# A conditioned transformer stack with attention, expert routing and MLP layers

A Trainium2 kernel in Tile, and a series of changes to it. Each change is traced through the code, then its result is given.

The kernel runs 256 tokens of width 1024 through a mixing layer, sixteen routed experts, and later gated, attention and MLP layers. Weights arrive by DMA in ring tiles; `split_next` cuts those named in `chunks` into chunks and makes a rounded part `wh` on ScalarE and a remainder `wl` on VectorE or GpSimd, and TensorE sums three products per chunk in PSUM. `chunk` hands the chunks out in list order, splits some ahead, and at each call runs one entry of `slow`, if there is one, and all of `later`, which hold deferred work such as emptying PSUM banks. In the mixing layer `fill` advances generators in `fillers`, first in, first out, so that projections are traced between attention steps. Pools with a fixed number of slots per tag, together with tracked reads and writes of each tile, order the engines.

## The inputs

The reference program's inputs, by name, type and shape:

~~~text
x: float32 [1, 256, 1024]
c: float32 [1, 1024]
ada_w: float32 [1, 1024, 6144]
ada_b: float32 [1, 6144]
norm_mix_w: float32 [1, 1024]
norm_ffn_w: float32 [1, 1024]
w_in: float32 [1, 1024, 5376]
q_norm_w: float32 [1, 64]
k_norm_w: float32 [1, 64]
hg_lower_bounds: float32 [1, 2, 512]
hg_norm_w: float32 [1, 128]
w_branch_att: float32 [1, 512, 1024]
w_branch_hg: float32 [1, 512, 1024]
w_out: float32 [1, 1024, 1024]
w_router: float32 [1, 1024, 16]
w_exp_gate: float32 [1, 16, 1024, 2048]
w_exp_up: float32 [1, 16, 1024, 2048]
w_exp_down: float32 [1, 16, 2048, 1024]
norm_g_2: float32 [2, 4, 1024]
a_w_in_2: float32 [1, 1024, 2048]
a_ln_g_2: float32 [1, 1024]
a_ln_b_2: float32 [1, 1024]
a_w_s_2: float32 [1, 8, 128, 128]
a_b_s_2: float32 [1, 8, 128]
a_w_out_2: float32 [1, 1024, 1024]
kv_norm_g_2: float32 [1024]
w_k_2: float32 [1024, 1024]
w_v_2: float32 [1024, 1024]
b_w_q_2: float32 [1, 1024, 1024]
b_rel_bias_2: float32 [1, 16, 513]
b_w_o_2: float32 [1, 1024, 1024]
w_up_2: float32 [2, 1024, 4096]
w_down_2: float32 [2, 4096, 1024]
~~~

## The kernel

This version passes the check below. Parts that the changes do not touch are left out, as marked.

~~~python
from contextlib import ExitStack
import concourse.bass as bass
import concourse.tile as tile
from concourse import mybir
from concourse._compat import with_exitstack
F32 = mybir.dt.float32
F32R = mybir.dt.float32r
I32 = mybir.dt.int32
BF16 = mybir.dt.bfloat16
U8 = mybir.dt.uint8
AF = mybir.ActivationFunctionType
ALU = mybir.AluOpType
AX = mybir.AxisListType
PSUM = bass.MemoryType.PSUM
DBG = {}
T = 256
D = 1024
NE = 16
CAP = 32
NH = 16
NW = 8
NR_LO = 3
@with_exitstack
def tile_kernel(ctx: ExitStack, tc: tile.TileContext, x, c, ada_w, ada_b, norm_mix_w, norm_ffn_w, w_in,
# ... lines 25 to 28 left out
    nc = tc.nc
    ctx.enter_context(tc.manual_schedule())
    V, S, G, P = nc.vector, nc.scalar, nc.gpsimd, nc.tensor
    def dbg(name, ap):
        if name in DBG:
            nc.sync.dma_start(DBG[name], ap)
    def dram(t, off, ap):
        return bass.AP(tensor=t.tensor, offset=t.offset + off, ap=ap)
    ring_lo = ctx.enter_context(tc.tile_pool(name="ring_lo", bufs=1))
    ring = [ring_lo.tile([128, 4096], F32, name=f"ring{i}") for i in range(NR_LO)]
    const = ctx.enter_context(tc.tile_pool(name="const", bufs=1))
    small = ctx.enter_context(tc.tile_pool(name="small", bufs=4))
    hi = ExitStack()
    loads = []
    def add(name, dst, src, parts=1):
        loads.append((name, dst, src, parts))
    def kj(t, n_total, k0, n0, nk, nn, off=0):
        return dram(t, off + k0 * n_total + n0, [[8 * n_total, 128], [n_total, nk], [1, nn]])
    def km(t, n_total, m0, n0, nm, nn, off=0):
        return dram(t, off + (m0 * 128) * n_total + n0, [[n_total, 128], [128 * n_total, nm], [1, nn]])
    def add_ada(i):
        for h in range(2):
            add(f"ada{i}", (4, 1024), kj(ada_w, 6144, 4 * h, 1024 * i, 4, 1024))
    chunks = []
    def cut(name, kind, n=4):
        for q in range(n):
            chunks.append((name, q, n, kind))
# ... lines 56 to 79 left out
    FF = 2048
    for e in range(NE):
# ... lines 82 to 84 left out
        for cc in range(4):
            add(f"ed{e}", (4, D), dram(w_exp_down, (e * FF + cc * 512) * D, [[4 * D, 128], [D, 4], [1, D]]),
                4 if (e, cc) == (NE - 1, 3) else 1)
    n_ab = len(loads)
    def add_cols(name, t, n_total, n0, off=0, lead=False):
        for h in range(2):
            add(name, (8, 512), km(t, n_total, 0, n0 + 512 * h, 8, 512, off=off))
            cut(name, "rows" if lead and h == 0 else "cols")
    def add_rows(name, t, r0, off=0, n_total=D, n0=0):
        for h in range(2):
            add(name, (4, 1024), km(t, n_total, r0 // 128 + 4 * h, n0, 4, 1024, off=off),
                4 if (name, h) == ("a_v", 0) else 1)
            cut(name, "rows")
    add_rows("a_v", a_w_in_2, 0, n_total=2048, n0=1024)
    add_cols("a_u", a_w_in_2, 2048, 0)
    add_rows("a_o", a_w_out_2, 0)
# ... lines 101 to 142 left out
    def more():
        i = len(ring)
        p = hi.enter_context(tc.tile_pool(name=f"ring_hi{i}", bufs=1, side="right"))
        ring.append(p.tile([128, 4096], F32, name=f"ring{i}"))
        return i
    def widen(n):
        for _ in range(n):
            free.append(more())
        issue()
# ... lines 152 to 154 left out
    def release(i):
        free.append(i)
        issue()
# ... lines 158 to 163 left out
    AHEAD = 3
    def split_next(E=V):
        i = len(wq)
        name, q, n, kind = chunks[i]
        pool = pWs[0] if i < n_a else pWs[1 + (i - n_a) % NW // (NW // 2)]
        wh = pool.tile([128, 1024], F32R, name="wh")
        wl = pool.tile([128, 1024], F32R, name="wl")
        if q == 0:
            open_tile.append(take(name))
        w = open_tile[0][1]
        a, b = w.shape[1:]
        if kind == "rows":
            w = w[:, q * a // n:(q + 1) * a // n].rearrange("p a b -> p (a b)")
        else:
            w = w[:, :, q * b // n:(q + 1) * b // n]
            wh = wh.rearrange("p (a b) -> p a b", a=a)
            wl = wl.rearrange("p (a b) -> p a b", a=a)
        S.copy(wh, w)
        E.tensor_tensor(out=wl, in0=w, in1=wh, op=ALU.subtract)
        if q == n - 1:
            done(open_tile.pop(0)[0])
        wq.append((wh, wl))
    def ahead(n):
        while len(wq) < min(cur[0] + n, len(chunks)):
            split_next()
    def chunk(name, n=None):
        i = cur[0]
        assert chunks[i][0] == name
        n = 1 + ((AHEAD if cur[0] >= n_a else 2) if n is None else n)
        ahead(n if i >= n_a else min(n, n_a - i))
        if slow:
            slow.pop(0)()
        while later:
            later.pop(0)()
        cur[0] += 1
        r = wq[i]
        wq[i] = None
        return r
# ... lines 202 to 208 left out
    def rows_mm(o, w, a, k, tk, start, stop):
        for i, (s, x_) in enumerate(((0, w[0]), (0, w[1]), (1, w[0]))):
            P.matmul(o, lhsT=a[:, s, k, tk], rhs=x_, start=(start and i == 0), stop=(stop and i == 2))
    ccol = const.tile([128, 8], F32, name="ccol")
    nf = const.tile([128, 8], F32, name="nf")
    nc.sync.dma_start(ccol, dram(c, 0, [[8, 128], [1, 8]]))
    xt = const.tile([128, 2, D], F32, name="xt")
# ... lines 216 to 235 left out
    grow = const.tile([40, 128], F32, name="grow")
    gcol = const.tile([128, 5, 8], F32, name="gcol")
    eps = const.tile([128, 2], F32, name="eps")
    zero = const.tile([128, 1], F32, name="zero")
# ... lines 240 to 242 left out
    A = ExitStack()
    pa = A.enter_context(tc.tile_pool(name="pa", bufs=1))
    warm = const.tile([128, 2], F32, name="warm")
    cact = pa.tile([128, 8, 36], F32, name="cact")
# ... lines 247 to 249 left out
    pini = ini.enter_context(tc.tile_pool(name="pini", bufs=1))
    jp = pini.tile([128, 128], I32, name="jp")
    G.iota(jp, pattern=[[1, 128]], base=0, channel_multiplier=0)
    pp = pini.tile([128, 128], I32, name="pp")
    G.iota(pp, pattern=[[0, 128]], base=0, channel_multiplier=1)
    xor = pini.tile([128, 128], I32, name="xor")
    V.tensor_tensor(out=xor, in0=jp, in1=pp, op=ALU.bitwise_xor)
    ident = const.tile([128, 128], F32, name="ident")
    V.tensor_scalar(ident, xor, 0.0, None, op0=ALU.is_equal)
    anti = const.tile([128, 128], F32, name="anti")
    V.tensor_scalar(anti, xor, 127.0, None, op0=ALU.is_equal)
    pick = const.tile([128, 4], F32, name="pick")
    V.tensor_scalar(pp[:, 0:4], pp[:, 0:4], 31, None, op0=ALU.bitwise_and)
    V.tensor_tensor(out=pick, in0=pp[:, 0:4], in1=jp[:, 0:4], op=ALU.is_equal)
    masks = pa.tile([128, 7, 128], U8, name="masks")
# ... lines 265 to 267 left out
    aff = const.tile([128, 2, NE], F32, name="aff")
    slot = const.tile([128, 2, NE], F32, name="slot")
    mc = const.tile([128, 2, 8], F32, name="mc")
    g2b = const.tile([128, D], F32, name="g2b")
    iota32 = const.tile([128, 32], F32, name="iota32")
    G.iota(iota32, pattern=[[1, 32]], base=1, channel_multiplier=0, allow_small_or_imprecise_dtypes=True)
    brow = pa.tile([128, D], F32, name="brow", tag="scr")[:32, :128]
# ... lines 275 to 278 left out
    def rstd_of(ss, n, k, e=0):
        r = small.tile([128, k], F32, name="rstd", tag=f"rstd{k}")
        S.activation(r, ss, AF.Sqrt, bias=eps[:, e:e + 1], scale=1.0 / n)
        V.reciprocal(r, r)
        return r
    M = ExitStack()
    pl = M.enter_context(tc.tile_pool(name="pl", bufs=1))
    WA = ExitStack()
    pWs.append(WA.enter_context(tc.tile_pool(name="pWa", bufs=3)))
    L = ExitStack()
    pd = L.enter_context(tc.tile_pool(name="pd", bufs=1))
    AT = ExitStack()
    pt = AT.enter_context(tc.tile_pool(name="pt", bufs=2))
    pss = ExitStack()
    pst = pss.enter_context(tc.tile_pool(name="pst", bufs=2, space=PSUM))
    psk = ExitStack()
    ps = psk.enter_context(tc.tile_pool(name="ps", bufs=6, space=PSUM))
    def bank(name="bk"):
        return ps.tile([128, 512], F32, name=name, tag="bk")
    def two(o):
        return o.rearrange("p (m t) -> p m t", m=2)
    def tok(t):
        return slice(t * 128, t * 128 + 128)
# ... lines 302 to 311 left out
    def ada_unit(i):
        if slow:
            slow.pop(0)()
        while later:
            later.pop(0)()
        b = ada_mm(i, i - 2)
        def evac():
            for n in range(2):
                V.tensor_tensor(out=mods[:, 512 * n:512 * n + 512], in0=b[n], in1=mods[:, 512 * n:512 * n + 512],
                                op=ALU.add)
        later.append(evac)
        yield
    def bcast(row, n):
        o = bank("bc")
        P.matmul(o, lhsT=pick[:, row:row + 1].to_broadcast([128, 128]), rhs=mods[:, n * 512:n * 512 + 512],
                 start=True, stop=True)
        return o
# ... lines 329 to 335 left out
    sc1 = pd.tile([128, 8], F32, name="sc1")
    sh1 = pd.tile([128, 8], F32, name="sh1")
    ss0 = small.tile([128, 2], F32, name="ss", tag="ss")
    xn = pt.tile([128, 2, D], F32, name="xn", tag="big8", bufs=1)
# ... lines 340 to 346 left out
    mods = pa.tile([128, D], F32, name="mods")
    G.memset(mods, 0.0)
    G.dma_start(mods[0:4], dram(ada_b, 2 * D, [[D, 4], [1, D]]))
    lmx = pd.tile([128, 8], F32, name="lmx")
    lsum = pd.tile([128, 8], F32, name="lsum")
    lb = pd.tile([128, 8], F32, name="lb")
    lbc = pd.tile([128, 8], F32, name="lbc")
    hT = pl.tile([128, 2, 8, T], F32R, name="hT", tag="hT")
    h32 = pt.tile([128, 512], F32, name="h32", tag="xq", bufs=1).rearrange("p (j t) -> p j t", j=2)
    ada_bank = [None] * 8
    mrow = pa.tile([128, 4, T], F32, name="mrow", tag="q0")
    xT = [None] * 4
    ws0 = [None] * 8
    def load(n):
        o = bank("load")
        for _ in range(n):
            P.matmul(o[:, :288], lhsT=ident, rhs=cact.rearrange("p k n -> p (k n)"), start=True, stop=True)
    load(5)
    bcol = pst.tile([128, 32], F32, name="bcol", tag="tr")
    def x_turn(j2):
        tr = pst.tile([128, 2, T], F32, name="trh", tag="tr")
# ... lines 368 to 392 left out
    def win_high(j):
        ws0[j] = [pWs[0].tile([128, 1024], F32R, name=n) for n in ("wh", "wl")]
# ... lines 395 to 397 left out
    ssq = small.tile([128, 2, 10], F32, name="ssq", tag="ssq", bufs=1)
    rq = small.tile([128, 2, 10], F32, name="rq", tag="rq", bufs=1)
# ... lines 400 to 408 left out
    bias = pd.tile([128, 32], F32, name="bias")
# ... lines 410 to 416 left out
    rc = pt.tile([128, 2, 32], F32, name="rc", bufs=1)
    rs = pt.tile([128, 2, 32], F32, name="rs", bufs=1)
    nw = pt.tile([128, 2, 64], F32, name="nw", bufs=1)
    bq = [bank("q") for _ in range(2)]
    for j in range(8):
# ... lines 422 to 436 left out
        else:
            ahead(2)
            for t in range(2):
                squares(bq[t], pa.tile([128, D], F32, name="sq", tag="scr")[:, :512], ssq[:, t, 0:8])
# ... lines 441 to 474 left out
        if j == 5:
            free.append(2)
            issue()
    def cols_unit(name, evac):
        for m in range(4):
            w = chunk(name)
            if m % 2 == 0:
                o = two(bank(name))
            cols_mm(o[:, m % 2], w, hT)
            if m % 2:
                later.append(lambda q=m // 2, o=o: evac(q, o))
            yield
    def rows_unit(name, nn, evac, own=False):
        o = [(pst.tile([128, 512], F32, name=name, tag="tr") if own else bank(name))[:, :nn] for _ in range(2)]
        n = 1024 // nn
        for k in range(8):
            if k % n == 0:
                w = chunk(name)
            i = k % n
            for t in range(2):
                rows_mm(o[t], [x_[:, i * nn:i * nn + nn] for x_ in w], hT, k, tok(t), k == 0, k == 7)
            if k == 7:
                for t in range(2):
                    later.append(lambda t=t: evac(t, o[t]))
            if i == n - 1:
                yield
    wr = pa.tile([128, 8, NE], F32, name="wr")
    hgw = pd.tile([128, 128], F32, name="hgw")
    rt = pt.tile([128, 2, 2, 2, 64], F32, name="rt", bufs=1)
# ... lines 504 to 511 left out
    def norm_rope(src, nh, s, t, r, dst):
        n = nh * 64
        hold_ = []
        def turn_():
            xq = pt.tile([128, 512], F32, name="xq", tag="xq", bufs=1)
# ... lines 517 to 519 left out
            sq = pa.tile([128, D], F32, name="sq", tag="scr")
# ... lines 521 to 537 left out
    qT = pt.tile([128, 4, T], F32, name="qT", bufs=1)
    kT = pt.tile([128, T], F32, name="kT", bufs=1)
    vtok = pt.tile([128, 2, 128], F32, name="vtok", bufs=1)
    qr = pt.tile([128, 2, 8, 64], F32, name="qr", tag="big8", bufs=1)
    kr = pt.tile([128, 2, 2, 64], F32, name="kr", bufs=1)
# ... lines 543 to 545 left out
    def evac_kv(t, o):
        ok[t] = o
        squares(o[:, 0:128], kr[:, t].rearrange("p h f -> p (h f)"), ssq[:, t, 8:10])
        S.copy(vtok[:, t], o[:, 128:256])
        if t == 1:
            slow.append(lambda: head_rstd(slice(8, 10)))
            for t in range(2):
                norm_rope(ok[t][:, 0:128], 2, 1, t, rq[:, t, 8:10], kr[:, t])
                a, b = slow.pop(), slow.pop()
                slow.append(lambda a=a, b=b: (b(), a()))
    qq = pd.tile([128, 2, 4, T], F32, name="qq", tag="qq")
    q0 = pa.tile([128, 4, T], F32, name="q0", tag="q0")
    hv = pd.tile([128, 2, 512], F32, name="hv", tag="hv")
    hgate = pd.tile([128, 2, 512], F32, name="hgate", tag="hgate")
# ... lines 560 to 562 left out
    ks = pd.tile([128, 4, T], F32, name="ks", tag="ks")
    def evac_z(d, q, o):
        f2, k2 = ff[:, d, 2 * q:2 * q + 2], kk[:, d, 2 * q:2 * q + 2]
        S.activation(f2, o, AF.Sigmoid)
        S.activation(k2, o, AF.Sigmoid, scale=-1.0)
        for m in range(2):
            i = d * 4 + 2 * q + m
            G.tensor_scalar(f2[:, m], f2[:, m], lbc[:, i:i + 1], lb[:, i:i + 1], op0=ALU.mult, op1=ALU.add)
            G.tensor_scalar(k2[:, m], k2[:, m], lbc[:, i:i + 1], None, op0=ALU.mult)
        G.tensor_scalar(f2, f2, 1e-6, None, op0=ALU.max)
# ... lines 573 to 580 left out
    def evac_copy(dst, t, o):
        (S.copy if t else V.tensor_copy)(dst[:, t], o)
    fillers = []
    def fill(n=1):
        while n and fillers:
            if next(fillers[0], "end") == "end":
                fillers.pop(0)
            else:
                n -= 1
    def drain():
        while later:
            later.pop(0)()
        while slow:
            slow.pop(0)()
    later.append(lambda: evac_z(0, 0, bz[0]))
    slow.insert(1, lambda: evac_z(0, 1, bz[1]))
    fillers += [rows_unit("kv", 256, evac_kv, True), cols_unit("zb", lambda q, o: evac_z(1, q, o)),
                cols_unit("hq", evac_hq), ada_unit(2), rows_unit("hv", 512, lambda t, o: evac_copy(hv, t, o)),
                ada_unit(3), rows_unit("hgate", 512, lambda t, o: evac_copy(hgate, t, o))]
    fill(2 + 4 + 1)
    G.dma_start(wr, dram(w_router, 0, [[8 * NE, 128], [NE, 8], [1, NE]]))
    G.dma_start(hgw, dram(hg_norm_w, 0, [[0, 128], [1, 128]]))
    for i in range(4):
        G.dma_start(grow[8 * i:8 * i + 8], dram(norm_g_2, 2 * i * D, [[128, 8], [1, 128]]))
    G.dma_start(grow[32:40], dram(kv_norm_g_2, 0, [[128, 8], [1, 128]]))
    for m in (0, 1, 2, 4, 3):
        tr = pst.tile([128, 2, 128], F32, name="trq", tag="tr")
        for t in range(2):
            src = qr[:, t, 2 * m:2 * m + 2] if m < 4 else kr[:, t]
            P.transpose(tr[:, t], src.rearrange("p h f -> p (h f)"), ident)
        (S.copy if m % 2 else V.tensor_copy)(qT[:, m] if m < 4 else kT, tr.rearrange("p t i -> p (t i)"))
        fill(m != 3)
    drain()
    oT = pl.tile([128, 2, 4, T], F32R, name="oT", tag="oT")
    prs = pt.tile([128, 2, 2, 2, T], F32, name="prs", tag="big8", bufs=1)
# ... lines 616 to 622 left out
    def softmax(m, sb):
        pr = prs[:, m % 2]
        nm = small.tile([128, 2, 2], F32, name="nm", tag="nms", bufs=2)
        sm = small.tile([128, 2, 2], F32, name="sm", tag="sms", bufs=2)
# ... lines 627 to 640 left out
    def weights_t(m):
        pT = []
        for s in range(2):
            tr = pst.tile([128, 2, T], F32, name="trp", tag="tr")
            for t in range(2):
                for kt in range(2):
                    P.transpose(tr[:, kt, tok(t)], prs[:, m % 2, s, t, kt * 128:kt * 128 + 128], ident)
            p_ = pt.tile([128, 2, T], F32, name="pT", tag="pT", bufs=2)
            (S.copy if s else V.tensor_copy)(p_, tr)
            pT.append(p_)
        return pT, tr
    def mix_values(m, pT, o):
        o = o.rearrange("p a b -> p (a b)")
        for kt in range(2):
            for s in range(2):
                P.matmul(o[s * 64:s * 64 + 64, :T], lhsT=vtok[:, kt, s * 64:s * 64 + 64],
                         rhs=pT[s][:, kt], start=(kt == 0), stop=(kt == 1))
        S.copy(oT[:, 0, m], o[:, :T])
        V.tensor_tensor(out=oT[:, 1, m], in0=o[:, :T], in1=oT[:, 0, m], op=ALU.subtract)
# ... lines 660 to 673 left out
    pv = L.enter_context(tc.tile_pool(name="pv", bufs=1))
    i_gm, gm = reserve()
    mg, sg = (gm[:, i].rearrange("p (m t) -> p m t", t=T) for i in range(2))
    def evac_gate(dst, h, q, o):
        S.activation(dst[:, 4 * h + 2 * q:4 * h + 2 * q + 2], o, AF.Sigmoid)
    def branch(name, src, evac):
        for m2 in range(4):
            w = chunk(name)
            o = two(bank(name))
            for m in range(2):
                cols_mm(o[:, m], w, src, 128 * m, 4)
            later.append(lambda m2=m2, o=o: evac(slice(2 * m2, 2 * m2 + 2), o))
            yield
    def evac_ba(ms, o):
        V.tensor_tensor(out=mg[:, ms], in0=o, in1=mg[:, ms], op=ALU.mult)
    wrg = pa.tile([128, 8, NE], F32, name="wrg")
    lcs = pa.tile([128, NE], F32, name="lcs")
    def modulation():
        mcol = pst.tile([128, 8, 2], F32, name="mcol", tag="tr")
        for j in range(8):
            P.matmul(mcol[:, j], lhsT=mods[:, j::8], rhs=pick[:, 1:3], start=True, stop=True)
        V.tensor_copy(mc[:, 0], mcol[:, :, 0])
        V.scalar_tensor_tensor(mc[:, 1], mcol[:, :, 1], 1.0, nf, op0=ALU.add, op1=ALU.mult)
        V.tensor_tensor(out=wrg, in0=wr, in1=mc[:, 1].unsqueeze(2).to_broadcast([128, 8, NE]), op=ALU.mult)
        yield
    def shifted():
        lc = bank("lc")[:, :NE]
        for j in range(8):
            P.matmul(lc, lhsT=mc[:, 0, j:j + 1].to_broadcast([128, 128]), rhs=wr[:, j], start=(j == 0), stop=(j == 7))
        V.tensor_copy(lcs, lc)
    def evac_hgate():
        for t in range(2):
            s_ = pv.tile([128, 512], F32, name="s_", tag="s_")
            S.activation(s_, hgate[:, t], AF.Sigmoid)
            G.tensor_tensor(out=hgate[:, t], in0=hgate[:, t], in1=s_, op=ALU.mult)
            hv_ = hgate[:, t].rearrange("p (h f) -> p h f", f=128)
            G.tensor_tensor(out=hv_, in0=hv_, in1=hgw.unsqueeze(1).to_broadcast([128, 4, 128]), op=ALU.mult)
    fillers += [cols_unit("ga0", lambda q, o: evac_gate(mg, 0, q, o)), ada_unit(4),
                cols_unit("ga1", lambda q, o: evac_gate(mg, 1, q, o)), branch("wba", oT, evac_ba), ada_unit(5)]
    fillers += [cols_unit("gh0", lambda q, o: evac_gate(sg, 0, q, o)), modulation(),
                cols_unit("gh1", lambda q, o: evac_gate(sg, 1, q, o))]
    atd = pv.tile([128, 2, 4, 128], F32, name="atd", tag="atd")
    ato = pv.tile([128, 2, 4, 128], F32, name="ato", tag="ato")
    def at(a, h, t):
        return a[:, h, tok(t)]
    def level_mm(kop, qop):
# ... lines 720 to 725 left out
        return os
    os = level_mm(lambda h, t: at(ks, h, t), lambda h, t: at(q0, h, t))
    for t in range(2):
        V.tensor_tensor(out=atd[:, t], in0=os[t].rearrange("p (h i) -> p h i", h=4),
# ... lines 730 to 738 left out
    def even_odd(w):
        kx = pa.tile([128, 4, T], F32, name="kx", tag="scr")
# ... lines 741 to 743 left out
    for lvl in range(7):
# ... lines 745 to 760 left out
        for t in range(2):
            V.copy_predicated(atd[:, t], masks[:, lvl].unsqueeze(1).to_broadcast([128, 4, 128]),
                              os[t].rearrange("p (h i) -> p h i", h=4))
        fill(3)
# ... lines 765 to 767 left out
    for b in range(2):
        o = bank("lv")
        for h in range(4):
            P.matmul(o[:, h * 128:h * 128 + 128], lhsT=at(kk[:, b], h, b), rhs=at(qq[:, 1 - b], h, 1 - b),
                     start=True, stop=True)
        S.copy(ato[:, b], o.rearrange("p (h i) -> p h i", h=4))
    release(i_kf)
    dbg("atd", atd)
    ohT = pl.tile([128, 2, 4, T], F32R, name="ohT", tag="oT")
    rstd_of(eps, 1, 2)
    ogo = []
    for it in range(2):
        o = bank("go")
        for h in range(4):
            hs = slice(h * 128, h * 128 + 128)
            P.matmul(o[:, hs], lhsT=atd[:, it, h], rhs=hv[:, it, hs], start=True, stop=False)
            P.matmul(o[:, hs], lhsT=ato[:, 1 - it, h], rhs=hv[:, 1 - it, hs], start=False, stop=True)
        ogo.append(o)
    on = pd.tile([128, 2, 512], F32, name="on", tag="ks")
    ssg = small.tile([128, 2, 4], F32, name="ssg", tag="ssg")
    rg = small.tile([128, 2, 4], F32, name="rg", tag="rg")
# ... lines 789 to 800 left out
    g1b = pa.tile([128, D], F32, name="g1b", tag="q0")
    for n in range(2):
        S.copy(g1b[:, n * 512:n * 512 + 512], bcast(0, n))
    for it in range(2):
        tr = pst.tile([128, 4, 128], F32, name="trg", tag="tr")
        for h in range(4):
            P.transpose(tr[:, h], on[:, it, h * 128:h * 128 + 128], ident)
        S.copy(ohT[:, 0, :, tok(it)], tr)
        V.tensor_tensor(out=ohT[:, 1, :, tok(it)], in0=tr, in1=ohT[:, 0, :, tok(it)], op=ALU.subtract)
    shifted()
    L.close()
    widen(2)
    mp = pl.tile([128, 2, 8, T], F32R, name="mp", tag="hT")
    def evac_bh(ms, o):
        V.tensor_tensor(out=sg[:, ms], in0=o, in1=sg[:, ms], op=ALU.mult)
        G.tensor_tensor(out=mg[:, ms], in0=mg[:, ms], in1=sg[:, ms], op=ALU.add)
        def parts():
            S.copy(mp[:, 0, ms], mg[:, ms])
            V.tensor_tensor(out=mp[:, 1, ms], in0=mg[:, ms], in1=mp[:, 0, ms], op=ALU.subtract)
        slow.append(parts)
    fillers.append(branch("wbh", ohT, evac_bh))
    fill(5)
    acc = [[bank("mix") for _ in range(2)] for _ in range(2)]
    ws = []
    def part(t, n, ks_):
        for k in ks_:
            rows_mm(acc[t][n], [x_[:, n * 512:n * 512 + 512] for x_ in ws[k]], mp, k, tok(t), k == 0, k == 7)
    def residual(t, n):
        ns = slice(n * 512, n * 512 + 512)
        V.tensor_tensor(out=acc[t][n], in0=acc[t][n], in1=g1b[:, ns], op=ALU.mult)
        V.tensor_tensor(out=xt[:, t, ns], in0=xt[:, t, ns], in1=acc[t][n], op=ALU.add)
# ... lines 832 to 839 left out
    x1T = pl.tile([128, 8, T], F32, name="x1T", tag="oT")
    lo = pst.tile([128, 2, NE], F32, name="lo", tag="tr")
    ss1 = small.tile([128, 2], F32, name="ss", tag="ss")
    def turn(t):
        sq = pa.tile([128, D], F32, name="sq", tag="scr")
        S.activation(sq, xt[:, t], AF.Square, accum_out=ss1[:, t:t + 1])
        for j in range(8):
            P.transpose(acc[t][j // 4][:, (j % 4) * 128:(j % 4) * 128 + 128], xt[:, t, j::8], ident)
        for n in range(2):
            (V.tensor_copy if t and not n else S.copy)(x1T[:, 4 * n:4 * n + 4, tok(t)],
                                             acc[t][n].rearrange("p (j t) -> p j t", j=4))
    def logits(t):
        for j in range(8):
            P.matmul(lo[:, t], lhsT=x1T[:, j, tok(t)], rhs=wrg[:, j], start=(j == 0), stop=(j == 7))
# ... lines 854 to 857 left out
    part(1, 0, (6, 7))
    turn(0)
    residual(1, 0)
    part(1, 1, (6, 7))
    logits(0)
    WA.close()
    widen(1)
    residual(1, 1)
    turn(1)
    load(1)
    logits(1)
    gb = [bcast(3, n) for n in range(2)]
    M.close()
    widen(2)
    tk = pa.tile([128, 4, T], F32, name="tk", tag="q0")
    ones, eq, pq, wk = (tk[:NE, i] for i in range(4))
    G.memset(ones, 1.0)
    r1 = rstd_of(ss1, D, 2)
    r1 = [r1[:, t:t + 1] for t in range(2)]
    dbg("x1", xt)
    nm = small.tile([128, 2], F32, name="nm", tag="nm", bufs=1)
    sm = small.tile([128, 2], F32, name="sm", tag="sm", bufs=1)
    for t in range(2):
        V.scalar_tensor_tensor(aff[:, t], lo[:, t], r1[t], lcs, op0=ALU.mult, op1=ALU.add)
    V.tensor_reduce(nm, aff, axis=AX.X, op=ALU.max)
    V.tensor_scalar(nm, nm, -1.0, None, op0=ALU.mult)
    for t in range(2):
        S.activation(aff[:, t], aff[:, t], AF.Exp, bias=nm[:, t:t + 1], accum_out=sm[:, t:t + 1])
    V.reciprocal(sm, sm)
    for t in range(2):
        V.tensor_scalar(aff[:, t], aff[:, t], sm[:, t:t + 1], None, op0=ALU.mult)
    dbg("aff", aff)
    for n in range(2):
        S.copy(g2b[:, n * 512:n * 512 + 512], gb[n])
    ta = pst.tile([NE, T], F32, name="ta", tag="tr")
    for t in range(2):
        P.transpose(ta[:, tok(t)], aff[:, t], ident)
    mx = small.tile([NE, 8], F32, name="mx", tag="mx", bufs=1)
    for r in range(4):
# ... lines 897 to 900 left out
    V.tensor_tensor(out=pq, in0=pq, in1=eq, op=ALU.mult)
    psk.close()
    B = ExitStack()
    psy = B.enter_context(tc.tile_pool(name="psy", bufs=1, space=PSUM))
    psb = B.enter_context(tc.tile_pool(name="psb", bufs=2, space=PSUM))
    y = [[psy.tile([128, 512], F32, name=f"y{t}{n}") for n in range(2)] for t in range(2)]
    def carry(t, n):
        P.matmul(y[t][n], lhsT=ident, rhs=xt[:, t, n * 512:n * 512 + 512], start=True, stop=False)
    carry(0, 0)
    carry(0, 1)
    carry(1, 0)
    tb = pst.tile([128, 2, NE], F32, name="tb", tag="tr")
    for t in range(2):
        P.transpose(tb[:, t], pq[:, tok(t)], ident[:NE, :NE])
    carry(1, 1)
    V.tensor_copy(slot, tb)
    dbg("slot1", slot)
    A.close()
    pb = B.enter_context(tc.tile_pool(name="pb", bufs=1))
    nbank = [0]
    def bank(name="bk"):
        nbank[0] += 1
        if nbank[0] % 2:
            return psb.tile([128, 512], F32, name=name, tag="bk")
        return pst.tile([128, 512], F32, name=name, tag="tr")
    xe = {}
    def gather(eg):
        oh = pb.tile([128, 2, 4, CAP], F32, name="oh", tag="oh")
# ... lines 929 to 935 left out
        t_ = pb.tile([128, 8, 128], F32, name="xe", tag="xe")
# ... lines 937 to 951 left out
    for e in range(NE):
        X = xe[e // 4]
        es = slice((e % 4) * 32, (e % 4) * 32 + 32)
        mw = pb.tile([128, T], F32, name="mw", tag="mw")
        wo = pb.tile([128, 2, 4, CAP], F32, name="wo", tag="wo")
# ... lines 957 to 964 left out
        for nm in ("eg", "eu"):
# ... lines 966 to 974 left out
            if nm == "eg":
                gs = pb.tile([128, 512], F32, name="gs", tag="gs")
# ... lines 977 to 981 left out
        hT_ = pb.tile([128, 4, 128], F32, name="hTe", tag="hTe")
# ... lines 983 to 991 left out
        ds_ = [gs, pb.tile([128, 512], F32, name="ds", tag="ds")]
        for n in range(2):
            V.tensor_tensor(out=ds_[n], in0=dn[n], in1=g2b[:, n * 512:n * 512 + 512], op=ALU.mult)
        if e == NE - 1:
            hi.close()
            for i in range(2):
                pWs.append(ctx.enter_context(tc.tile_pool(name=f"pW{i}", bufs=NW // 2, side="right")))
            split_next()
            split_next(G)
        for t in range(2):
            for n in range(2):
                P.matmul(y[t][n], lhsT=mw[:, t * 128:t * 128 + 128], rhs=ds_[n], start=False, stop=(e == NE - 1))
        if e == 1:
            o = bank("gc")
            P.transpose(o[:, 0:40], grow, ident[:40, :40])
            V.tensor_copy(gcol.rearrange("p a b -> p (a b)"), o[:, 0:40])
        if e % 4 == 3 and e < NE - 1:
            gather(e // 4 + 1)
    for t in range(2):
        V.tensor_copy(xt[:, t, 0:512], y[t][0])
        S.copy(xt[:, t, 512:1024], y[t][1])
    B.close()
    pss.close()
    split_next()
    dbg("x2", xt)
    if "x2" in DBG:
        return
    C = ExitStack()
    pc = C.enter_context(tc.tile_pool(name="pc", bufs=1))
    pn = C.enter_context(tc.tile_pool(name="pn", bufs=2))
    psa = C.enter_context(tc.tile_pool(name="psa", bufs=1, space=PSUM))
    ps = C.enter_context(tc.tile_pool(name="psc", bufs=4, space=PSUM))
    acc = [[psa.tile([128, 512], F32, name=f"acc{t}{n}") for n in range(2)] for t in range(2)]
    def bank(name="bk"):
        return ps.tile([128, 512], F32, name=name, tag="bk")
    def gvec(t, off):
        g = pn.tile([128, D], F32, name="gv", tag="gv")
        G.dma_start(g, dram(t, off, [[0, 128], [1, D]]))
        return g
    def pair(name):
        return pn.tile([128, 2, 8, T], F32R, name=name, tag="hn")
    def turn(t):
        for j in range(8):
            P.transpose(acc[t][j // 4][:, (j % 4) * 128:(j % 4) * 128 + 128], xt[:, t, j * 128:j * 128 + 128], ident)
    def turned(t, k, h):
        if k == 4:
            e = 255 - t * 128
            sl = slice(e, e - 128 if e > 128 else None, -1)
        else:
            sl = slice(t * 128, t * 128 + 128)
        for j in range(8):
            S.activation(h[:, 0, j, sl], acc[t][j // 4][:, (j % 4) * 128:(j % 4) * 128 + 128], AF.Copy,
                         scale=gcol[:, k, j:j + 1])
        for j in range(8):
            V.scalar_tensor_tensor(h[:, 1, j, sl], acc[t][j // 4][:, (j % 4) * 128:(j % 4) * 128 + 128],
                                   gcol[:, k, j:j + 1], h[:, 0, j, sl], op0=ALU.mult, op1=ALU.subtract)
    def rms_rows():
        ss = small.tile([128, 2], F32, name="ssr", tag="ssr")
        for t in range(2):
            sq = pn.tile([128, D], BF16, name="sqj", tag="sqj", bufs=1)
            S.activation(sq, xt[:, t], AF.Square, accum_out=ss[:, t:t + 1])
        return rstd_of(ss, D, 2)
    def spread(r, rev=False):
        o = bank("rr")
        for t in range(2):
            b = 1 - t if rev else t
            P.matmul(o[:, b * 128:b * 128 + 128], lhsT=r[:, t:t + 1].to_broadcast([128, 128]),
                     rhs=anti if rev else ident, start=True, stop=True)
        rr = pn.tile([128, T], F32, name="rr", tag="rr")
        V.tensor_copy(rr, o[:, :T])
        return rr
    def ws_unit(name, a, evac, m0=0, hooks={}):
        for m in range(m0, 8):
            w = chunk(name)
            hooks.get(m, lambda: None)()
            if m % 2 == 0:
                o = bank("wsu").rearrange("p (m t) -> p m t", m=2)
            cols_mm(o[:, m % 2], w, a)
            if m % 2:
                later.append(lambda q=m // 2, o=o: evac(q, o))
    def ts_row(a, k, t, w, first, last, ns=(0, 1)):
        tk = tok(t)
        for i, (s, x_) in enumerate(((0, w[0]), (0, w[1]), (1, w[0]))):
            for n in ns:
                P.matmul(acc[t][n], lhsT=a[:, s, k, tk], rhs=x_[:, n * 512:n * 512 + 512],
                         start=(first and k == 0 and i == 0), stop=(last and k == 7 and i == 2))
    def ts_unit(name, a, first=True, last=True):
# ... lines 1079 to 1082 left out
    class Residual:
        def __init__(self, t, g):
            self.t, self.g = t, g
            self.ss = small.tile([128, 2], F32, name="ss2", tag="ss2")
            self.gx = g2b.rearrange("p (n d) -> p n d", n=2)
        def bank(self, n):
            sq = pn.tile([128, D], BF16, name="sqj", tag="sqj", bufs=1)
            S.activation(sq[:, :512], acc[self.t][n], AF.Square, accum_out=self.ss[:, n:n + 1])
            if n == 1:
                self.r = small.tile([128, 1], F32, name="rstd", tag="rstd1")
                S.activation(self.r, self.ss[:, 1:2], AF.Sqrt, bias=self.ss[:, 0:1], scale=1.0 / D)
            V.tensor_tensor(out=self.gx[:, n], in0=acc[self.t][n], in1=self.g[:, 512 * n:512 * n + 512], op=ALU.mult)
            if n == 0:
                V.tensor_scalar(self.ss[:, 0:1], self.ss[:, 0:1], 1.0 / D, 1e-6, op0=ALU.mult, op1=ALU.add)
            else:
                V.reciprocal(self.r, self.r)
        def add(self, n):
            xv = xt[:, self.t, 512 * n:512 * n + 512]
            V.scalar_tensor_tensor(xv, self.gx[:, n], self.r, xv, op0=ALU.mult, op1=ALU.add)
    def finish(name, src, first, g, ks, nxt=None, hooks={}):
        for k in range(4):
            hooks.get(k, lambda: None)()
            w = chunk(name, 3 + k)
            for t in range(2):
                ts_row(src, k, t, w, first, False)
        hooks.get(4, lambda: None)()
        ws = [chunk(name, 0) for _ in range(4)]
        R = [Residual(t, g) for t in range(2)]
        def part(t, n, ks_=range(4, 8)):
            for k in ks_:
                ts_row(src, k, t, ws[k - 4], False, True, (n,))
        part(0, 0)
        ahead(3)
        part(0, 1)
        R[0].bank(0)
        part(1, 0)
        R[0].bank(1)
        R[0].add(0)
        R[0].add(1)
        if ks is None:
            nc.sync.dma_start(dram(out, 0, [[D, 128], [1, D]]), xt[:, 0])
            part(1, 1)
            for n in range(2):
                R[1].bank(n)
            for n, E in ((0, nc.sync), (1, S)):
                R[1].add(n)
                E.dma_start(dram(out, 128 * D + 512 * n, [[D, 128], [1, 512]]), xt[:, 1, 512 * n:512 * n + 512])
            return
        ahead(4)
        hs = [pair("hn") for _ in ks]
        part(1, 1, (4,))
        turn(0)
        part(1, 1, (5, 6, 7))
        turned(0, ks[0], hs[0])
        R[1].bank(0)
        ws = [chunk(nxt, 0) for _ in range(4)]
        o = {}
        def cols(t, k_):
            if t not in o:
                o[t] = bank("tf")
            b = 1 - t if ks[0] == 4 else t
            for k in k_:
                rows_mm(o[t], [x_[:, (k % 2) * 512:(k % 2) * 512 + 512] for x_ in ws[k // 2]], hs[0], k, tok(b),
                        k == 0, k == 7)
        cols(0, range(4))
        R[1].bank(1)
        R[1].add(0)
        R[1].add(1)
        turn(1)
        cols(0, range(4, 8))
        turned(1, ks[0], hs[0])
        cols(1, range(8))
        ahead(1)
        r = rms_rows()
        ahead(2)
        return hs, r, o
    def mlp(l, state, ks, nxt):
# ... lines 1160 to 1164 left out
        for t in range(2):
            z = pn.tile([128, 512], F32, name="z", tag="w2k", bufs=4)
            S.activation(z, tf[t], AF.Relu, scale=r[:, t:t + 1])
            zt.append(z)
        def back(t):
# ... lines 1170 to 1172 left out
            z = pn.tile([128, 512], F32, name="z", tag="w2k", bufs=4)
# ... lines 1174 to 1178 left out
        def evac(q, o):
            z = pn.tile([128, 2, T], F32, name="z", tag="w2k", bufs=4)
# ... lines 1181 to 1193 left out
    uT = pc.tile([128, 8, T], F32, name="uT", tag="b2")
    wsl = uT[:, 4:8].rearrange("p g (h i) -> p (g h) i", h=2)
    G.dma_start(wsl, dram(a_w_s_2, 0, [[128, 128], [128 * 128, 8], [1, 128]]))
    wsT = pc.tile([128, 8, 128], F32, name="wsT")
    bsb = g2b.rearrange("p (g i) -> p g i", g=8)
    G.dma_start(g2b, dram(a_b_s_2, 0, [[0, 128], [1, D]]))
    def spatial_weights():
        for g4 in range(2):
            o = bank("ws")
            for g in range(4):
                P.transpose(o[:, g * 128:g * 128 + 128], wsl[:, 4 * g4 + g], ident)
            V.tensor_copy(wsT[:, 4 * g4:4 * g4 + 4], o.rearrange("p (g i) -> p g i", g=4))
        V.memset(wsT[64:128, :, 0:64], 0.0)
    a = pair("hn")
    for t in range(2):
        turn(t)
        turned(t, 0, a)
    lng = gvec(a_ln_g_2, 0)
    lnb = gvec(a_ln_b_2, 0)
    ws = [chunk("a_v", 0) for _ in range(3)]
    for t in range(2):
        for k in range(3):
            ts_row(a, k, t, ws[k], True, False)
    r = rms_rows()
    for k in range(3, 8):
        w = chunk("a_v")
        if k == 6:
            spatial_weights()
        for t in range(2):
            ts_row(a, k, t, w, True, True)
    rr = spread(r)
    v = pc.tile([128, 2, D], F32, name="v", tag="b1")
    def ln_a(t):
        bst = small.tile([128, 2, 6], F32, name="bst", tag="bst")
        mv = small.tile([128, 2], F32, name="mv", tag="mv")
        for n in range(2):
            ns = slice(n * 512, n * 512 + 512)
            S.activation(v[:, t, ns], acc[t][n], AF.Gelu_apprx_tanh, scale=r[:, t:t + 1])
            V.bn_stats(bst[:, n], v[:, t, ns])
        V.bn_aggr(mv, bst.rearrange("p a b -> p (a b)"))
        return mv
# ... lines 1235 to 1243 left out
    def evac_u(q, o):
# ... lines 1245 to 1247 left out
        ub[q] = pn.tile([128, 2, 2, 128], F32, name="ub", tag="w2k", bufs=4)
        G.tensor_tensor(out=ub[q], in0=u_.rearrange("p g (t i) -> p g t i", t=2),
                        in1=bsb[:, 2 * q:2 * q + 2].unsqueeze(2).to_broadcast([128, 2, 2, 128]), op=ALU.mult)
    def spatial(q):
        o = bank("sv").rearrange("p (g t i) -> p g t i", g=2, t=2)
        for gg in range(2):
            for t in range(2):
                g = 2 * q + gg
                P.matmul(o[:, gg, t], lhsT=v[:, t, g * 128:g * 128 + 128], rhs=wsT[:, g], start=True, stop=True)
        gs_ = slice(2 * q, 2 * q + 2)
        u_ = uT[:, gs_]
        V.tensor_tensor(out=u_, in0=o.rearrange("p g t i -> p g (t i)"), in1=u_, op=ALU.mult)
        G.tensor_tensor(out=u_, in0=u_, in1=ub[q].rearrange("p g t i -> p g (t i)"), op=ALU.add)
        def parts():
            S.copy(gt_[:, 0, gs_], u_)
            V.tensor_tensor(out=gt_[:, 1, gs_], in0=u_, in1=gt_[:, 0, gs_], op=ALU.subtract)
        slow.append(parts)
    mvs.append(ln_a(0))
    gt_ = pair("gt")
    ws_unit("a_u", a, evac_u, 0, {1: lambda: mvs.append(ln_a(1)), 2: ln_b, 6: lambda: spatial(0),
                                  7: lambda: spatial(1)})
    g1 = gvec(norm_g_2, 1 * D)
    state = finish("a_o", gt_, True, g1, [1], "up00", {0: lambda: spatial(2), 1: lambda: spatial(3)})
    dbg("m0", xt)
    (a_kv, a_q), r, tf = mlp(0, state, [4, 2], "w_k")
    dbg("l0", xt)
    kTc = pc.tile([128, 8, T], F32, name="kTc", tag="b1")
    vc = pc.tile([128, 2, D], F32, name="vc", tag="b2")
    rcol = small.tile([128, 2], F32, name="rcol", tag="rcol")
# ... lines 1277 to 1281 left out
    for t in range(2):
        b = 1 - t
        z = pn.tile([128, 512], F32, name="z", tag="w2k", bufs=4)
        S.activation(z, tf[t], AF.Copy, scale=rcol[:, b:b + 1])
        kt_.append(z)
    rev = spread(r, rev=True)
    r8 = small.tile([128, 2], F32, name="r8", tag="rstd2")
# ... lines 1289 to 1309 left out
    def queries(m):
# ... lines 1311 to 1313 left out
        qts[m] = pn.tile([128, T], F32, name="qt", tag="qt", bufs=2)
        V.tensor_tensor(out=qts[m], in0=o[:, :T], in1=rr8, op=ALU.mult)
    def scores(m):
# ... lines 1317 to 1324 left out
        sc = [pn.tile([128, 384], F32, name="sc", tag="w2k", bufs=4) for _ in range(2)]
        mx_ = small.tile([128, 2, 2], F32, name="mxc", tag="mxc")
        sm = small.tile([128, 2, 2], F32, name="smc", tag="smc")
# ... lines 1328 to 1343 left out
    def weights_t(m):
        pTs[m] = []
        for s in range(2):
            tr = bank("trp")
            for i, b in enumerate((0, 2, 1)):
                P.transpose(tr[:, i * 128:i * 128 + 128], prs[m][s][:, b * 128:b * 128 + 128], ident)
            p_ = pn.tile([128, 384], F32, name="pTc", tag="pTc", bufs=2)
            V.tensor_copy(p_, tr[:, :384])
            pTs[m].append(p_)
        del prs[m]
    def mix_values(m):
        pT = pTs.pop(m)
        o = bank("oc")
        for s in range(2):
            vs = slice((2 * m + s) * 64, (2 * m + s) * 64 + 64)
            P.matmul(o[s * 64:s * 64 + 64, :T], lhsT=vc[:, 1, vs], rhs=pT[s][:, :256], start=True, stop=False)
        for s in range(2):
            vs = slice((2 * m + s) * 64, (2 * m + s) * 64 + 64)
            P.matmul(o[s * 64:s * 64 + 64, 128:T], lhsT=vc[:, 0, vs], rhs=pT[s][:, 256:384], start=False, stop=True)
        S.copy(oc[:, 0, m], o[:, :T])
        V.tensor_tensor(out=oc[:, 1, m], in0=o[:, :T], in1=oc[:, 0, m], op=ALU.subtract)
# ... lines 1365 to 1378 left out
    state = finish("w_o", oc, True, g1, [3], "up10",
                   {0: lambda: weights_t(5), 1: last_scores, 2: lambda: mix_values(6), 3: lambda: weights_t(7),
                    4: lambda: mix_values(7)})
    dbg("m1", xt)
    mlp(1, state, None, None)
    C.close()
_INS = ['x', 'c', 'ada_w', 'ada_b', 'norm_mix_w', 'norm_ffn_w', 'w_in', 'q_norm_w', 'k_norm_w', 'hg_lower_bounds',
# ... lines 1386 to 1388 left out
_OUTS = [((1, 256, 1024), 'float32')]
# ... lines 1390 to 1397 left out
def kernel(**inputs):
# ... lines 1399 to 1406 left out
    for name in _INS + ['rope_cos', 'rope_sin']:
# ... lines 1408 to 1410 left out
        args.append(nc.dram_tensor(f"in_{name}_dram", a.shape, _mybir.dt.from_np(a.dtype), kind="ExternalInput").ap())
    for i, (shape, dtype) in enumerate(_OUTS):
        dt = _mybir.dt.from_np(_np.dtype(dtype))
        args.append(nc.dram_tensor(f"out_{i}_dram", shape, dt, kind="ExternalOutput").ap())
# ... lines 1415 to 1420 left out
~~~

## The check

Each version is built for the chip and then run in the instruction-level simulator with its race detector on. The run must end, and the outputs must be finite and agree with the reference within bounds. A version can fail by a data race (a PSUM bank conflict among them), a semaphore race, a deadlock, NaN or inf, wrong values, a read of memory that it has not written, or a refusal by the build. The simulator fills memory that was never written with NaN and refuses most reads of bytes that still belong to an earlier tile. Tile gives a tile its slot at its first write; tiles of one tag take their slots in the order in which the code first writes them, while other ready work may be reordered; a deadlock over slots is found when the kernel is built.

## Change 1, to the kernel above

~~~diff
--- before.py
+++ after.py
@@ -1062,6 +1062,7 @@
         return rr
     def ws_unit(name, a, evac, m0=0, hooks={}):
         for m in range(m0, 8):
+            hooks.get(-m, lambda: None)()
             w = chunk(name)
             hooks.get(m, lambda: None)()
             if m % 2 == 0:
@@ -1144,7 +1145,7 @@
             for k in k_:
                 rows_mm(o[t], [x_[:, (k % 2) * 512:(k % 2) * 512 + 512] for x_ in ws[k // 2]], hs[0], k, tok(b),
                         k == 0, k == 7)
-        cols(0, range(4))
+        cols(0, range(6))
         R[1].bank(1)
         R[1].add(0)
         R[1].add(1)
~~~

The change makes ws_unit look up a hook under -m before each chunk call, and widens the first cols(0, ...) call in finish from range(4) to range(6). Two things are to be checked: whether the two cols(0, ...) calls together add each k from 0 to 7 into o[0] exactly once, and whether the -m lookup at m = 0 runs no hook a second time.

`rows_mm` issues three matmuls into its bank for each k, with `start` only at k == 0 and `stop` only at k == 7. `cols(0, range(6))` now adds k = 0 to 5 into `o[0]`. The second call is still `cols(0, range(4, 8))` and adds k = 4 to 7. That is ten values of k and 30 matmuls where eight and 24 make the product. `turn(1)` between them writes `acc[1]`, two other banks.

By the Trainium skill's PSUM page, a matmul without the first flag adds where the written bit is set. The repeats at k = 4 and 5, both from `ws[2]`, carry no `start`, so their products stand twice in `o[0]`. `finish` returns this bank as `tf[0]`, which `S.activation(z, tf[t], AF.Relu, scale=r[:, t:t + 1])` reads. `cols(1, range(8))` stays right.

At m = 0 the key -m is 0, but the "a_u" call passes only the keys 1, 2, 6 and 7, so no hook of it runs twice. The first token block enters the following layer with a wrong sum.

Verdict: it gives wrong values.

Result: the version gave wrong values.

~~~text
output 0 (1, 256, 1024): relative error 1.267e-01 (under 2e-2 is asked for); farthest at (0, 112, 342): 31.927520751953125 for 18.98443603515625
~~~

## Change 2, to the kernel above

~~~diff
--- before.py
+++ after.py
@@ -914,7 +914,6 @@
         P.transpose(tb[:, t], pq[:, tok(t)], ident[:NE, :NE])
     carry(1, 1)
     V.tensor_copy(slot, tb)
-    dbg("slot1", slot)
     A.close()
     pb = B.enter_context(tc.tile_pool(name="pb", bufs=1))
     nbank = [0]
@@ -996,8 +995,6 @@
             hi.close()
             for i in range(2):
                 pWs.append(ctx.enter_context(tc.tile_pool(name=f"pW{i}", bufs=NW // 2, side="right")))
-            split_next()
-            split_next(G)
         for t in range(2):
             for n in range(2):
                 P.matmul(y[t][n], lhsT=mw[:, t * 128:t * 128 + 128], rhs=ds_[n], start=False, stop=(e == NE - 1))
~~~

The change drops the slot1 debug call and the two split_next calls made in the last expert, leaving the one after pss.close(). Two things are to be checked: whether chunk and ahead still split every a_v chunk, in order, before ts_row reads it, and whether the ring tile taken for a_v stays valid until the later split_next reads it and is then released without a deadlock.

`split_next` takes `i = len(wq)` and `chunk` asserts `chunks[i][0] == name`, so chunks are cut in list order whoever calls. Below `n_a`, `chunk` caps `ahead` at `n_a - i`. The one call left, after `pss.close()`, puts `wq` one entry ahead. In `ws = [chunk("a_v", 0) for _ in range(3)]` n is 1, so the first call cuts nothing and the next two cut one each. Every pair is in `wq` before `ts_row` reads it. Chunks 0 to 3 share a pool with `bufs=NW // 2`, four slots per tag, so none of these cuts waits for a slot.

The first a_v ring tile is taken at `q == 0` and given back by `done(open_tile.pop(0)[0])` at `q == 3`. In the kernel, q = 3 is cut by the `chunk("a_v")` at k = 3, with n = 4 and three a_v entries in `wq`. The changed code arrives there with the same three entries, so the last read and `done` keep their place. The reads of q = 0 to 2 come earlier than that, and all follow `hi.close()` in both orders.

Verdict: it passes the check.

Result: the version passed the check.

## Change 3, to the kernel above

~~~diff
--- before.py
+++ after.py
@@ -1019,8 +1019,8 @@
     C = ExitStack()
     pc = C.enter_context(tc.tile_pool(name="pc", bufs=1))
     pn = C.enter_context(tc.tile_pool(name="pn", bufs=2))
+    ps = C.enter_context(tc.tile_pool(name="psc", bufs=4, space=PSUM))
     psa = C.enter_context(tc.tile_pool(name="psa", bufs=1, space=PSUM))
-    ps = C.enter_context(tc.tile_pool(name="psc", bufs=4, space=PSUM))
     acc = [[psa.tile([128, 512], F32, name=f"acc{t}{n}") for n in range(2)] for t in range(2)]
     def bank(name="bk"):
         return ps.tile([128, 512], F32, name=name, tag="bk")
@@ -1030,20 +1030,22 @@
         return g
     def pair(name):
         return pn.tile([128, 2, 8, T], F32R, name=name, tag="hn")
-    def turn(t):
+    def turn(t, o=None):
+        o = o or acc[t]
         for j in range(8):
-            P.transpose(acc[t][j // 4][:, (j % 4) * 128:(j % 4) * 128 + 128], xt[:, t, j * 128:j * 128 + 128], ident)
-    def turned(t, k, h):
+            P.transpose(o[j // 4][:, (j % 4) * 128:(j % 4) * 128 + 128], xt[:, t, j * 128:j * 128 + 128], ident)
+    def turned(t, k, h, o=None):
+        o = o or acc[t]
         if k == 4:
             e = 255 - t * 128
             sl = slice(e, e - 128 if e > 128 else None, -1)
         else:
             sl = slice(t * 128, t * 128 + 128)
         for j in range(8):
-            S.activation(h[:, 0, j, sl], acc[t][j // 4][:, (j % 4) * 128:(j % 4) * 128 + 128], AF.Copy,
+            S.activation(h[:, 0, j, sl], o[j // 4][:, (j % 4) * 128:(j % 4) * 128 + 128], AF.Copy,
                          scale=gcol[:, k, j:j + 1])
         for j in range(8):
-            V.scalar_tensor_tensor(h[:, 1, j, sl], acc[t][j // 4][:, (j % 4) * 128:(j % 4) * 128 + 128],
+            V.scalar_tensor_tensor(h[:, 1, j, sl], o[j // 4][:, (j % 4) * 128:(j % 4) * 128 + 128],
                                    gcol[:, k, j:j + 1], h[:, 0, j, sl], op0=ALU.mult, op1=ALU.subtract)
     def rms_rows():
         ss = small.tile([128, 2], F32, name="ssr", tag="ssr")
~~~

The change opens the PSUM pool psc before psa and gives turn and turned an optional bank list o that defaults to acc[t]. Two things are to be checked: whether every earlier reader of the PSUM banks, the copies out of y included, finishes before psc and psa tiles reuse them, and whether each existing turn and turned call still resolves o to the same acc[t] banks.

A [128, 512] F32 tile fills one 2 KiB bank. Before this point `pst` has 2 banks, `psy` 4 and `psb` 2, all eight; afterwards `psc` and `psa` take 4 each. The copies `V.tensor_copy(xt[:, t, 0:512], y[t][0])` and `S.copy(xt[:, t, 512:1024], y[t][1])` are traced before `B.close()` and `pss.close()`, and both new pools open after those closes. A tile's release depends on all of its accessors, so a first write into any of the eight banks waits for its old readers, whichever pool gets it. `ts_row` starts each sum with `start=(first and k == 0 and i == 0)`, which by the Trainium skill's PSUM page clears the written bits the former tenant left. Between the two pool lines nothing uses `ps`; `bank` is defined below both.

The printed calls are `turn(0)`, `turn(1)`, `turn(t)` and `turned` with three arguments. Each leaves `o` as None, so `o = o or acc[t]` yields the list of two banks, and `j // 4` indexes 0 and 1 of it as the old expression did. The dictionary `o` in `finish` is a different local name.

Verdict: it passes the check.

Result: the version passed the check.

## Change 4, on top of change 3

This one passes the check and is taken as given; later changes start from it.

~~~diff
--- before.py
+++ after.py
@@ -701,6 +701,7 @@
         for j in range(8):
             P.matmul(lc, lhsT=mc[:, 0, j:j + 1].to_broadcast([128, 128]), rhs=wr[:, j], start=(j == 0), stop=(j == 7))
         V.tensor_copy(lcs, lc)
+        yield
     def evac_hgate():
         for t in range(2):
             s_ = pv.tile([128, 512], F32, name="s_", tag="s_")
@@ -711,7 +712,7 @@
     fillers += [cols_unit("ga0", lambda q, o: evac_gate(mg, 0, q, o)), ada_unit(4),
                 cols_unit("ga1", lambda q, o: evac_gate(mg, 1, q, o)), branch("wba", oT, evac_ba), ada_unit(5)]
     fillers += [cols_unit("gh0", lambda q, o: evac_gate(sg, 0, q, o)), modulation(),
-                cols_unit("gh1", lambda q, o: evac_gate(sg, 1, q, o))]
+                cols_unit("gh1", lambda q, o: evac_gate(sg, 1, q, o)), shifted()]
     atd = pv.tile([128, 2, 4, 128], F32, name="atd", tag="atd")
     ato = pv.tile([128, 2, 4, 128], F32, name="ato", tag="ato")
     def at(a, h, t):
@@ -874,7 +875,6 @@
     G.memset(ones, 1.0)
     r1 = rstd_of(ss1, D, 2)
     r1 = [r1[:, t:t + 1] for t in range(2)]
-    dbg("x1", xt)
     nm = small.tile([128, 2], F32, name="nm", tag="nm", bufs=1)
     sm = small.tile([128, 2], F32, name="sm", tag="sm", bufs=1)
     for t in range(2):
@@ -886,7 +886,6 @@
     V.reciprocal(sm, sm)
     for t in range(2):
         V.tensor_scalar(aff[:, t], aff[:, t], sm[:, t:t + 1], None, op0=ALU.mult)
-    dbg("aff", aff)
     for n in range(2):
         S.copy(g2b[:, n * 512:n * 512 + 512], gb[n])
     ta = pst.tile([NE, T], F32, name="ta", tag="tr")
@@ -901,8 +900,8 @@
     V.tensor_tensor(out=pq, in0=pq, in1=eq, op=ALU.mult)
     psk.close()
     B = ExitStack()
+    psb = B.enter_context(tc.tile_pool(name="psb", bufs=2, space=PSUM))
     psy = B.enter_context(tc.tile_pool(name="psy", bufs=1, space=PSUM))
-    psb = B.enter_context(tc.tile_pool(name="psb", bufs=2, space=PSUM))
     y = [[psy.tile([128, 512], F32, name=f"y{t}{n}") for n in range(2)] for t in range(2)]
     def carry(t, n):
         P.matmul(y[t][n], lhsT=ident, rhs=xt[:, t, n * 512:n * 512 + 512], start=True, stop=False)
@@ -914,7 +913,6 @@
         P.transpose(tb[:, t], pq[:, tok(t)], ident[:NE, :NE])
     carry(1, 1)
     V.tensor_copy(slot, tb)
-    dbg("slot1", slot)
     A.close()
     pb = B.enter_context(tc.tile_pool(name="pb", bufs=1))
     nbank = [0]
@@ -1064,6 +1062,7 @@
         return rr
     def ws_unit(name, a, evac, m0=0, hooks={}):
         for m in range(m0, 8):
+            hooks.get(-m, lambda: None)()
             w = chunk(name)
             hooks.get(m, lambda: None)()
             if m % 2 == 0:
@@ -1146,12 +1145,12 @@
             for k in k_:
                 rows_mm(o[t], [x_[:, (k % 2) * 512:(k % 2) * 512 + 512] for x_ in ws[k // 2]], hs[0], k, tok(b),
                         k == 0, k == 7)
-        cols(0, range(4))
+        cols(0, range(6))
         R[1].bank(1)
         R[1].add(0)
         R[1].add(1)
         turn(1)
-        cols(0, range(4, 8))
+        cols(0, range(6, 8))
         turned(1, ks[0], hs[0])
         cols(1, range(8))
         ahead(1)
@@ -1207,18 +1206,22 @@
             V.tensor_copy(wsT[:, 4 * g4:4 * g4 + 4], o.rearrange("p (g i) -> p g i", g=4))
         V.memset(wsT[64:128, :, 0:64], 0.0)
     a = pair("hn")
-    for t in range(2):
-        turn(t)
-        turned(t, 0, a)
+    xT = [bank("xT") for _ in range(4)]
+    for t in range(2):
+        turn(t, xT[2 - 2 * t:4 - 2 * t])
+        turned(t, 0, a, xT[2 - 2 * t:4 - 2 * t])
+        if t == 0:
+            split_next()
     lng = gvec(a_ln_g_2, 0)
     lnb = gvec(a_ln_b_2, 0)
     ws = [chunk("a_v", 0) for _ in range(3)]
     for t in range(2):
         for k in range(3):
             ts_row(a, k, t, ws[k], True, False)
-    r = rms_rows()
     for k in range(3, 8):
         w = chunk("a_v")
+        if k == 4:
+            r = rms_rows()
         if k == 6:
             spatial_weights()
         for t in range(2):
@@ -1267,12 +1270,10 @@
     mvs.append(ln_a(0))
     gt_ = pair("gt")
     ws_unit("a_u", a, evac_u, 0, {1: lambda: mvs.append(ln_a(1)), 2: ln_b, 6: lambda: spatial(0),
-                                  7: lambda: spatial(1)})
+                                  -7: lambda: spatial(1)})
     g1 = gvec(norm_g_2, 1 * D)
     state = finish("a_o", gt_, True, g1, [1], "up00", {0: lambda: spatial(2), 1: lambda: spatial(3)})
-    dbg("m0", xt)
     (a_kv, a_q), r, tf = mlp(0, state, [4, 2], "w_k")
-    dbg("l0", xt)
     kTc = pc.tile([128, 8, T], F32, name="kTc", tag="b1")
     vc = pc.tile([128, 2, D], F32, name="vc", tag="b2")
     rcol = small.tile([128, 2], F32, name="rcol", tag="rcol")
@@ -1381,7 +1382,6 @@
     state = finish("w_o", oc, True, g1, [3], "up10",
                    {0: lambda: weights_t(5), 1: last_scores, 2: lambda: mix_values(6), 3: lambda: weights_t(7),
                     4: lambda: mix_values(7)})
-    dbg("m1", xt)
     mlp(1, state, None, None)
     C.close()
 _INS = ['x', 'c', 'ada_w', 'ada_b', 'norm_mix_w', 'norm_ffn_w', 'w_in', 'q_norm_w', 'k_norm_w', 'hg_lower_bounds',
~~~

## Change 5, on top of change 4

~~~diff
--- before.py
+++ after.py
@@ -12,7 +12,6 @@
 ALU = mybir.AluOpType
 AX = mybir.AxisListType
 PSUM = bass.MemoryType.PSUM
-DBG = {}
 T = 256
 D = 1024
 NE = 16
@@ -29,9 +28,6 @@
     nc = tc.nc
     ctx.enter_context(tc.manual_schedule())
     V, S, G, P = nc.vector, nc.scalar, nc.gpsimd, nc.tensor
-    def dbg(name, ap):
-        if name in DBG:
-            nc.sync.dma_start(DBG[name], ap)
     def dram(t, off, ap):
         return bass.AP(tensor=t.tensor, offset=t.offset + off, ap=ap)
     ring_lo = ctx.enter_context(tc.tile_pool(name="ring_lo", bufs=1))
@@ -93,7 +89,7 @@
     def add_rows(name, t, r0, off=0, n_total=D, n0=0):
         for h in range(2):
             add(name, (4, 1024), km(t, n_total, r0 // 128 + 4 * h, n0, 4, 1024, off=off),
-                4 if (name, h) == ("a_v", 0) else 1)
+                4 if name == "a_v" else 1)
             cut(name, "rows")
     add_rows("a_v", a_w_in_2, 0, n_total=2048, n0=1024)
     add_cols("a_u", a_w_in_2, 2048, 0)
@@ -701,7 +697,6 @@
         for j in range(8):
             P.matmul(lc, lhsT=mc[:, 0, j:j + 1].to_broadcast([128, 128]), rhs=wr[:, j], start=(j == 0), stop=(j == 7))
         V.tensor_copy(lcs, lc)
-        yield
     def evac_hgate():
         for t in range(2):
             s_ = pv.tile([128, 512], F32, name="s_", tag="s_")
@@ -712,7 +707,7 @@
     fillers += [cols_unit("ga0", lambda q, o: evac_gate(mg, 0, q, o)), ada_unit(4),
                 cols_unit("ga1", lambda q, o: evac_gate(mg, 1, q, o)), branch("wba", oT, evac_ba), ada_unit(5)]
     fillers += [cols_unit("gh0", lambda q, o: evac_gate(sg, 0, q, o)), modulation(),
-                cols_unit("gh1", lambda q, o: evac_gate(sg, 1, q, o)), shifted()]
+                cols_unit("gh1", lambda q, o: evac_gate(sg, 1, q, o))]
     atd = pv.tile([128, 2, 4, 128], F32, name="atd", tag="atd")
     ato = pv.tile([128, 2, 4, 128], F32, name="ato", tag="ato")
     def at(a, h, t):
@@ -773,7 +768,6 @@
                      start=True, stop=True)
         S.copy(ato[:, b], o.rearrange("p (h i) -> p h i", h=4))
     release(i_kf)
-    dbg("atd", atd)
     ohT = pl.tile([128, 2, 4, T], F32R, name="ohT", tag="oT")
     rstd_of(eps, 1, 2)
     ogo = []
@@ -994,26 +988,26 @@
             hi.close()
             for i in range(2):
                 pWs.append(ctx.enter_context(tc.tile_pool(name=f"pW{i}", bufs=NW // 2, side="right")))
-            split_next()
-            split_next(G)
         for t in range(2):
             for n in range(2):
                 P.matmul(y[t][n], lhsT=mw[:, t * 128:t * 128 + 128], rhs=ds_[n], start=False, stop=(e == NE - 1))
+            if e == NE - 1:
+                if t == 0:
+                    V.tensor_copy(xt[:, t, 0:512], y[t][0])
+                    split_next()
+                    S.copy(xt[:, t, 512:1024], y[t][1])
+                    split_next(G)
+                else:
+                    V.tensor_copy(xt[:, t, 0:512], y[t][0])
+                    S.copy(xt[:, t, 512:1024], y[t][1])
         if e == 1:
             o = bank("gc")
             P.transpose(o[:, 0:40], grow, ident[:40, :40])
             V.tensor_copy(gcol.rearrange("p a b -> p (a b)"), o[:, 0:40])
         if e % 4 == 3 and e < NE - 1:
             gather(e // 4 + 1)
-    for t in range(2):
-        V.tensor_copy(xt[:, t, 0:512], y[t][0])
-        S.copy(xt[:, t, 512:1024], y[t][1])
     B.close()
     pss.close()
-    split_next()
-    dbg("x2", xt)
-    if "x2" in DBG:
-        return
     C = ExitStack()
     pc = C.enter_context(tc.tile_pool(name="pc", bufs=1))
     pn = C.enter_context(tc.tile_pool(name="pn", bufs=2))
@@ -1062,7 +1056,6 @@
         return rr
     def ws_unit(name, a, evac, m0=0, hooks={}):
         for m in range(m0, 8):
-            hooks.get(-m, lambda: None)()
             w = chunk(name)
             hooks.get(m, lambda: None)()
             if m % 2 == 0:
@@ -1145,7 +1138,7 @@
             for k in k_:
                 rows_mm(o[t], [x_[:, (k % 2) * 512:(k % 2) * 512 + 512] for x_ in ws[k // 2]], hs[0], k, tok(b),
                         k == 0, k == 7)
-        cols(0, range(6))
+        cols(0, range(4))
         R[1].bank(1)
         R[1].add(0)
         R[1].add(1)
~~~

The change removes debug code, splits both a_v loads into four parts, makes shifted a plain call again, moves the y copies into the last expert, and restores the earlier ws_unit lookup and range(4). Two things are to be checked: whether ws_unit still calls every hook passed, spatial(1) included, before gt_ is read, and whether the two cols(0, ...) calls cover each k exactly once.

The version it starts from passes `-7: lambda: spatial(1)` in the "a_u" call, and `ws_unit` reached that key through `hooks.get(-m, lambda: None)()`. The change deletes this lookup and keeps the key. With m from 0 to 7, `hooks.get(m, lambda: None)()` finds 1, 2 and 6 and never -7. `spatial(q)` queues `parts`, the writer of `gt_[:, :, 2 * q:2 * q + 2]`; q = 0, 2 and 3 are still called, so indices 2 and 3 of `gt_` get no writer.

`finish("a_o", gt_, ...)` runs `ts_row(src, k, t, w, first, False)` for k = 0 to 3. At k = 2 its matmuls load `a[:, s, 2, tk]` from `gt_`, bytes this tile never wrote, in memory that earlier tiles, such as the ring tiles of `hi.close()`, may have held. The read is refused; a chip would multiply stale data.

The second place is broken too: `cols(0, range(4))` and `cols(0, range(6, 8))` leave out k = 4 and 5. That stands behind the k loop of the same `finish`, so the read of `gt_` is met first.

Verdict: it reads memory that it has not written, or goes out of bounds.

Result: the version read memory that it had not written, or went out of bounds.

~~~text
RuntimeError: Attempt to read data for sbuf tensor gt_5266 (id: 367) accessed memory that's potentially conflicting with
  - ring9_2604 (line 142, id: 237)
~~~
